# A change to a kernel

A Trainium2 kernel in raw Bass. Each change is traced through the code before it is run; then its result is given, and at the end why.

## The inputs

From the reference program:

~~~python
D_MODEL = 1024
BATCH = 1
SEQ = 256
DEPTH = 2
N_MIXERS = 2
N_MLSTM = (DEPTH + 1) // 2
N_HGRN = DEPTH // 2
CHUNK = 64
M_HEADS = 8
M_DV = D_MODEL // M_HEADS
M_DQK = M_DV // 2
M_QK = M_HEADS * M_DQK
M_V = M_HEADS * M_DV
M_PROJ = 2 * M_QK + 2 * M_V + 2 * M_HEADS
CONV_K = 4
IGATE_CAP = 15.0
HG_EXPAND = 128
HG_HEADS = D_MODEL // HG_EXPAND
HG_DK = HG_EXPAND
HG_DV = D_MODEL // HG_HEADS
HG_PROJ = 2 * HG_HEADS * HG_DK + 2 * D_MODEL
D_FF = 2816
N_EXPERTS = 8
TOP_K = 2
D_FF_EXPERT = D_FF // 2
EPS = 1e-6
NEG = -1e30
F_FLOOR = 1e-30
DEPTH_2 = 1
MEM_LEN = 256
MOBA_HEADS = 8
MOBA_HEAD_DIM = 64
MOBA_BLOCK = 256
MOBA_TOPK = 3
FOX_HEADS = 8
FOX_HEAD_DIM = 64
MEM_HEADS = 4
MEM_HEAD_DIM = 128
Q_BLOCK = 128
ROPE_THETA = 500000.0
ROPE_FRACTION_DIV = 4
N_BRANCHES = 3
D_FF_2 = ((-((-8 * D_MODEL) // 3)) + 255) // 256 * 256
NORM_EPS = 1e-6
MOBA_WIDTH = MOBA_HEADS * MOBA_HEAD_DIM
FOX_WIDTH = FOX_HEADS * FOX_HEAD_DIM
MEM_WIDTH = MEM_HEADS * MEM_HEAD_DIM
def setup_inputs(seed=0):
    out = dict(first_inputs(seed))
    for name, value in second_inputs(seed + 1).items():
        if name != "x":
            out[name + "_2"] = value
    return out
def setup_inputs(seed=0):
    import zlib
    import numpy as np
    out = dict(_drawn_inputs(seed))
    spreads = {}
    factors = {'norm1_w': 3.685,
     'norm2_w': 2.859,
     'm_i_bias': 8.0,
     'm_conv_b': 8.0,
     'm_norm_w': 6.537,
     'h_norm_w': 4.588,
     'g_q_moba_2': 4.199,
     'g_k_moba_2': 5.651,
     'g_q_fox_2': 4.697,
     'g_k_fox_2': 4.615,
     'g_q_mem_2': 8.0,
     'g_k_mem_2': 8.0,
     'g_mem_2': 5.847,
     'b_forget_2': 32.272}
    for name, (base, spread) in spreads.items():
        noise = np.random.default_rng([zlib.crc32(name.encode()), seed]).standard_normal(out[name].shape)
        drawn = base * np.exp(spread * noise) if base else spread * noise
        out[name] = jnp.asarray(drawn.astype(out[name].dtype))
    for name, factor in factors.items():
        out[name] = (out[name] * factor).astype(out[name].dtype)
    return out
~~~

## The kernel

This version passes the check below. Parts that the changes do not touch are left out, as marked.

~~~python
from contextlib import ExitStack
import numpy as np
import concourse.bass as bass
from concourse import mybir
SEQ, D = 256, 1024
KT = D // 128
TT = SEQ // 128
M_HEADS, M_DQK, M_DV = 8, 64, 128
M_QK, M_V = M_HEADS * M_DQK, M_HEADS * M_DV
H_HEADS, H_D = 8, 128
D_FF, N_EXPERTS = 2816, 8
D_GROUP = D_FF // 2
# ... lines 13 to 19 left out
N_RAW_E = 6
UNIT = 2048
LEVELS = 7
# ... lines 23 to 29 stand in the diff
NORMED = ((0, 0, A_D, 0, 0), (1, A_D, A_D, 0, 1), (3, 2 * A_D, A_D, 1, 0), (4, 3 * A_D, A_D, 1, 1),
          (6, 4 * A_D, C_D, 2, 0), (None, 4 * A_D + C_D, C_D, 2, 1))
N_NORMED = len(NORMED)
PAIR_HEADS = 2 + 2 + 1 + 2 + 2 + 1 + 2 + 1
PAIR_FFN = PAIR_HEADS + 2 + 1 + 2 + 2
PAIR_LEVELS = PAIR_FFN + 16 + 2 + 2
PAIR_MOE = PAIR_LEVELS + 2 + 2 + 1 + 2 + 1 + 2
# ... lines 37 to 63 left out
FEATURE_TPS = (2, 4, 6, 8, 10, 12, 20, 22)
QK_TPS = FEATURE_TPS[-2] - 7
FEATURE_PAIRS = (2, PAIR_HEADS + 1, PAIR_FFN - 1, PAIR_LEVELS - 1,
# ... lines 67 to 96 left out
def shape_constants():
    c = np.zeros((128, C_COLS), np.float32)
    c[:, C_ID:C_ID + 128] = np.eye(128)
    row, col = np.arange(128)[:, None], np.arange(128)[None, :]
# ... lines 101 to 103 left out
    half = rot // 2
# ... lines 105 to 115 left out
    c[:, C_RANK:C_RANK + 8] = 8 - np.arange(8)
    for lev in range(LEVELS):
# ... lines 118 to 124 stand in the diff
    ALU, ACT, AX = mybir.AluOpType, mybir.ActivationFunctionType, mybir.AxisListType
    ctx = ExitStack()
    with ctx:
        ctx.enter_context(nc.allow_non_contiguous_dma(reason="small parameters"))
        def sb(name, shape, dt=fp):
            return ctx.enter_context(nc.sbuf_tensor(name, shape, dt))
        def sem(name):
            return ctx.enter_context(nc.semaphore(name))
# ... lines 133 to 135 left out
        X = sb("X", [128, TT, D])
        AHL = sb("AHL", [128, KT, 2, SEQ], fr)
        AH, AL = AHL[:, :, 0, :], AHL[:, :, 1, :]
        HH = sb("HH", [128, 12, SEQ], fr)
        HL = sb("HL", [128, 12, SEQ], fr)
        acc = sb("acc", [128, 3, UNIT])
        GB = sb("GB", [128, 2, D])
        cst = sb("cst", [128, C_COLS])
# ... lines 144 to 149 stand in the diff
        cond = sb("cond", [128, KT])
        wsm = sb("wsm", [128, KT, 88])
        gains = sb("gains", [128, 4 * A_D + 2 * C_D])
        col = sb("col", [128, 304])
        crowded = sb("crowded", [128, 1], i32)
        with ExitStack() as plain:
            AF = plain.enter_context(nc.sbuf_tensor("AF", [128, KT, SEQ], fp))
            TS = plain.enter_context(nc.sbuf_tensor("TS", [128, TT, D], fp))
            Z = plain.enter_context(nc.sbuf_tensor("Z", [128, 10240], fp))
        t_high = sb("t_high", [128, TT, D], fr)
        t_low = sb("t_low", [128, TT, D], fr)
# ... lines 161 to 163 left out
        ps = ctx.enter_context(nc.psum_tensor("ps", [128, 8, 512], fp))
# ... lines 165 to 172 left out
        lgt = col[:, 136:152].rearrange("p (i e) -> p i e", i=TT)
        oh = col[:, 152:184].rearrange("p (w i e) -> p w i e", w=2, i=TT)
        lg2 = col[:, 184:200].rearrange("p (i e) -> p i e", i=TT)
        io8 = col[:, 200:208]
        mm2 = col[:, 208:224].rearrange("p (w i) -> p w i", w=8)
        scl = col[:, 224:232]
        slot_of = col[:, 272:292].rearrange("p (i e) -> p i e", i=TT)
        slot_cur = col[:, 292:296].rearrange("p (i x) -> p i x", i=TT)
        gate_cur = col[:, 296:300].rearrange("p (i x) -> p i x", i=TT)
        crowd_f = col[:, 300:301]
# ... lines 183 to 191 left out
        ps_free = sem("ps_free")
# ... lines 193 to 203 left out
        ts_ready, tp_done, a_ready = sem("ts_ready"), sem("tp_done"), sem("a_ready")
        small_mm = sem("small_mm")
# ... lines 206 to 210 left out
        h_act, h_vec, f_set, u_free = sem("h_act"), sem("h_vec"), sem("f_set"), sem("u_free")
        l_kq, l_mm, l_free = sem("l_kq"), sem("l_mm"), [sem("l_free0"), sem("l_free1")]
# ... lines 213 to 218 stand in the diff
        tokens_set, crowd_set = sem("tokens_set"), sem("crowd_set")
        pick_set, place_tp, place_set = sem("pick_set"), sem("place_tp"), sem("place_set")
        e_gather, e_high, e_in = sem("e_gather"), sem("e_high"), sem("e_in")
# ... lines 222 to 227 stand in the diff
                                                        sem("t_tp"), sem("t_pt"), sem("t_o"), sem("t_y"))
        g_tanh = sem("g_tanh")
# ... lines 230 to 233 left out
        qk = Z[:, 0:2048].rearrange("p (k t) -> p k t", k=KT)
# ... lines 235 to 246 left out
        def h_decay(j, c):
# ... lines 248 to 250 left out
            base = 2048 - (4096 >> j)
            return hb[:, base + c * n:base + (c + 1) * n]
        Y = tok(Z[:, 0:2048])
        sil = Z[:, 2048:3072].rearrange("p (b n) -> p b n", b=2)
        hid = Z[:, 3072:4096].rearrange("p (b n) -> p b n", b=2)
        fwb = GB[:, 0, :]
        late_sums = Z[:, 0:2048]
        e_hid = acc[:, 1, :].rearrange("p (b j n) -> p b j n", b=2, j=TT)
# ... lines 259 to 265 stand in the diff
        FIRST_BANK = 6
        raw_ffn = raw_at[0:N_RAW] + [Z[:, 4096 + UNIT * i:4096 + UNIT * (i + 1)] for i in range(3)]
        qkv = Z[:, 0:7168].rearrange("p (j i n) -> p j i n", j=7, i=TT)
        mkv = Z[:, 7168:9216].rearrange("p (j i n) -> p j i n", j=2, i=TT)
        prb = Z[:, 9216:10240].rearrange("p (b n) -> p b n", b=2)
# ... lines 271 to 290 left out
        class Walk:
# ... lines 292 to 313 left out
            def next_pair(self):
                p, b = self.pair, self.pb
                self.pair, self.pb = p + 1, (b + 1) % 4
                return p, 2 * b
# ... lines 318 to 330 left out
        LEAD = 2
# ... lines 332 to 336 left out
        def _(sp):
# ... lines 338 to 384 left out
            def half(w, names, e, side=lambda j: None):
# ... lines 386 to 458 left out
            sp.dma_start(out_rows[:, :, 0:512], X[:, :, 0:512]).then_inc(out_done, 16)
            for i in range(TT):
                sp.wait_ge(out_ready, i + 2)
                sp.dma_start(out_rows[:, i, 512:D], X[:, i, 512:D]).then_inc(out_done, 16)
            sp.wait_ge(out_done, 48)
        @block.gpsimd
        def _(pool):
            pool.memset(ones[:, :], 1.0).then_inc(ones_set, 1)
            pool.wait_ge(columns_in, 16)
            pool.tensor_copy(wsm[:, :, 32:40], wsm[:, :, 8:16]).then_inc(columns_set, 1)
# ... lines 469 to 471 left out
            pool.memset(Y, 0.0).then_inc(sum_clear, 1)
        @block.scalar
        def _(act):
            steps = [0]
            def link(ins):
                steps[0] += 1
                ins.then_inc(act_step, 1)
                act.wait_ge(act_step, steps[0])
            act.dma_start(cst[:, C_ID:C_ID + 128], t["shape_consts"][:, C_ID:C_ID + 128]).then_inc(cst_in, 16)
# ... lines 481 to 491 left out
            act.dma_start(X[:, :, :], t["x"][0].rearrange("(i p) n -> p i n", p=128)).then_inc(x_in, 16)
# ... lines 493 to 507 left out
            def root(n, c0=0):
# ... lines 509 to 511 left out
            halves_set = [0]
            def second_half(scale, shift=None, split=True):
                n = halves_set[0]
                halves_set[0] += 1
                act.wait_ge(tp_done, FEATURE_TPS[n])
                bank = 2 * (FEATURE_PAIRS[n] % 4)
                for k in range(4):
                    src = ps[:, bank + k // 2, SEQ * (k % 2):SEQ * (k % 2) + SEQ]
                    if shift is None:
                        ins = act.activation(AF[:, 4 + k, :], src, ACT.Identity, scale=scale[:, 4 + k:5 + k])
                    else:
                        ins = act.activation(AF[:, 4 + k, :], src, ACT.Identity, bias=shift[:, 4 + k:5 + k],
                                             scale=scale[:, 4 + k:5 + k])
                if split:
# ... lines 526 to 531 stand in the diff
                for q in qs:
                    act.wait_ge(tp_done, FEATURE_TPS[n] - 1 + q)
                    bank = 2 * ((FEATURE_PAIRS[n] - 1 + q) % 4)
                    for k in range(4):
                        kk = 4 * q + k
                        act.activation(AH[:, kk, :], ps[:, bank + k // 2, SEQ * (k % 2):SEQ * (k % 2) + SEQ], ACT.Identity,
                                       scale=scale if isinstance(scale, float) else scale[:, kk:kk + 1]).then_inc(f_high, 1)
# ... lines 539 to 603 left out
            def memory_high(bank, q):
                for k in range(4):
                    kk = 4 * q + k
                    ins = act.activation(AH[:, kk, :], ps[:, bank + k // 2, SEQ * (k % 2):SEQ * (k % 2) + SEQ], ACT.Identity,
                                         scale=vec[:, V_GMEM + kk:V_GMEM + kk + 1])
# ... lines 609 to 618 left out
            def expert(v, e, tiles, last=False):
                first = v.unit - LEAD
# ... lines 621 to 660 left out
            def two_experts(v, e, last=False):
                first = v.unit - LEAD
# ... lines 663 to 781 left out
            for slot in range(M_HEADS + 1):
                if slot in (3, 7):
                    output_gate(slot // 4)
                if slot < M_HEADS:
# ... lines 786 to 790 left out
                    act.activation(em[:, h % 2, 256:384], ps[:, bank, 256:384], ACT.Exp, bias=gcol[:, 1, h:h + 1],
                                   scale=-1.0).then_inc(m_exp, 1)
# ... lines 793 to 854 left out
            def forget_out(c):
# ... lines 856 to 863 left out
                for k in range(4 * c, 4 * c + 4):
                    one = slice(SEQ * k, SEQ * k + SEQ)
                    ins = act.activation(flatA[:, one], flatA[:, one], ACT.Identity, bias=lbc[:, k:k + 1],
                                         scale=lbc[:, 8 + k:9 + k])
# ... lines 868 to 905 left out
            def normed_high(c):
# ... lines 907 to 909 left out
                for k in range(4):
                    kk = 4 * c + k
                    act.activation(HH[:, kk, :], ps[:, bank + k // 2, SEQ * (k % 2):SEQ * (k % 2) + SEQ], ACT.Identity,
                                   scale=vec[:, V_HNORM + kk:V_HNORM + kk + 1]).then_inc(n_high, 1)
# ... lines 914 to 948 left out
            root(8, 8)
# ... lines 950 to 952 left out
            h_hi(19)
            w.depth = N_RAW_E
# ... lines 955 to 961 stand in the diff
                bank = 2 * ((PAIR_MOE - 5 + i) % 4)
                act.activation(t_high[:, i, :].rearrange("p (b n) -> p b n", b=2), ps[:, bank:bank + 2, :], ACT.Copy)\
                   .then_inc(t_split, 1)
            act.wait_ge(g_vec, 3)
# ... lines 966 to 973 stand in the diff
                    expert(w.after_groups(e, E_PAIRS), e, tiles)
                expert(w.after_groups(N_EXPERTS - 1, E_PAIRS), N_EXPERTS - 1, tiles, True)
            with act.If(crowd > 0):
# ... lines 977 to 985 left out
            def memory_out(c):
# ... lines 987 to 989 left out
                act.sem_inc(ps_free, 1)
# ... lines 991 to 1011 left out
            def block_out(j):
# ... lines 1013 to 1015 left out
                act.sem_inc(ps_free, 1)
            def transposed_out(n):
                b, which = NORMED[n][3:5]
                act.wait_ge(tp_done, QK_TPS + n)
# ... lines 1020 to 1023 left out
                act.sem_inc(ps_free, 1)
# ... lines 1025 to 1029 left out
            def fox_rows():
                act.wait_ge(fcum_set, 1)
                for h in range(A_HEADS):
                    ins = act.activation(fox_l[:, h, :], fcum, ACT.Identity, bias=cst[:, C_FOX + 10 + h:C_FOX + 11 + h],
                                         scale=cst[:, C_FOX + 2 + h:C_FOX + 3 + h])
                ins.then_inc(fox_set, 1)
            for j in range(7):
                hi(w)
                if j == 1:
                    act.wait_ge(g_vec, 4)
                    link(act.activation(frow[:, 2, :], frow[:, 1, :], ACT.Exp, scale=-1.0))
                    act.activation(frow[:, 2, :], frow[:, 2, :], ACT.Ln, bias=1.0).then_inc(g_act, 1)
# ... lines 1042 to 1052 left out
            def exponential(gh):
# ... lines 1054 to 1058 left out
                for k, (c0, n) in enumerate(((0, n0), (n0, 256))):
                    ins = act.activation(prb[:, gh % 2, c0:c0 + n], ps[:, bank, c0:c0 + n], ACT.Exp,
                                         bias=nmx[:, 2 * (gh % 2) + k:2 * (gh % 2) + k + 1], scale=dh ** -0.5,
                                         accum_out=rsum[:, 2 * (gh % 2) + k:2 * (gh % 2) + k + 1])
                ins.then_inc(t_exp, 1)
            def gate(u):
# ... lines 1065 to 1069 left out
                act.sem_inc(ps_free, 1)
# ... lines 1071 to 1090 left out
        def _(pe):
            w = Walk()
            stage = [0]
            def pair(w):
                p, bank = w.next_pair()
                at_least(pe, ps_free, p - 3)
                return bank
# ... lines 1098 to 1101 left out
            inputs, halves_in = [0], [0]
            def input_half(q):
                if halves_in[0] < 2 * inputs[0] and q == halves_in[0] % 2:
                    halves_in[0] += 1
                    pe.wait_ge(a_ready, halves_in[0])
            def t_unit(w, bank, n=256, between=lambda: None):
# ... lines 1108 to 1111 left out
                for f in range(n // 128):
# ... lines 1113 to 1115 left out
                        ins = three(ps[:, bank, SEQ * f:SEQ * (f + 1)], wh[:, k, 128 * f:128 * (f + 1)],
                                    wl[:, k, 128 * f:128 * (f + 1)], AH[:, k, :], AL[:, k, :], k == 0, k == KT - 1)
# ... lines 1118 to 1123 stand in the diff
                wh = whi[:, h, 0:KT * n].rearrange("p (k n) -> p k n", k=KT)
                wl = wlo[:, h, 0:KT * n].rearrange("p (k n) -> p k n", k=KT)
                for f in range(n // 128):
                    cut = slice(128 * f, 128 * (f + 1))
# ... lines 1128 to 1156 left out
            def keep_busy(w, n, bank=None):
                if bank is None:
                    at_least(pe, ps_free, w.pair - 3)
                    bank = 2 * w.pb
                for _ in range(n):
                    pe.matmul(ps[:, bank, 0:SEQ], ident, ones[:, :], start=True, stop=True)
            def transposes(w, before=0):
                stage[0] += 1
                keep_busy(w, before)
                for q in range(2):
                    pe.wait_ge(ts_ready, 2 * stage[0] - 1 + q)
# ... lines 1168 to 1172 left out
                    ins.then_inc(tp_done, 1)
            def new_input(whole=False):
                inputs[0] += 1
                if whole:
                    halves_in[0] = 2 * inputs[0]
                    pe.wait_ge(a_ready, halves_in[0])
# ... lines 1179 to 1611 left out
                    m_unit(w, out_banks[c], k0, 4, KT, HH, HL, by_tile=c == 1 and k0 == 4)
                    h_steps(16 + 2 * (k0 // 4) + c, 1)
# ... lines 1614 to 1667 stand in the diff
                expert(w.after_groups(N_EXPERTS - 1, E_PAIRS), N_EXPERTS - 1, tiles, True)
            with pe.If(crowd > 0):
# ... lines 1670 to 1682 left out
            def mixed_transposes(q):
                pe.wait_ge(ts_ready, 2 * stage[0] - 1 + q)
# ... lines 1685 to 1689 left out
                ins.then_inc(tp_done, 1)
# ... lines 1691 to 1694 left out
            def qk_transposes(n):
# ... lines 1696 to 1702 left out
                ins.then_inc(tp_done, 1)
            assert w.pair == PAIR_QKV
            for j in range(7):
# ... lines 1706 to 1710 left out
                if j == 0:
# ... lines 1712 to 1716 left out
                    ins.then_inc(small_mm, 1)
# ... lines 1718 to 1822 left out
            for q in range(2):
# ... lines 1824 to 1828 left out
                ins.then_inc(tp_done, 1)
# ... lines 1830 to 1840 left out
        def _(dve):
            steps = [0]
            def link_count(n):
                dve.sem_inc(vec_step, n)
            def link(ins):
                steps[0] = steps[0] + 1
                ins.then_inc(vec_step, 1)
                dve.wait_ge(vec_step, steps[0])
            def both(ins, s, n):
                ins.then_inc(s, 1)
                dve.wait_ge(s, n)
            def free(w, ins):
                w.next_pair()
                ins.then_inc(ps_free, 1)
                dve.wait_ge(ps_free, w.pair)
            def bank_of(w):
                return 2 * w.pb
            def lo(w, n=UNIT):
                s, _ = w.next_raw()
                u, h = w.next_unit()
                dve.wait_ge(w_hi, u + 1)
                dve.tensor_tensor(wlo[:, h, 0:n], w.at[s][:, 0:n], whi[:, h, 0:n].bitcast(fp), ALU.subtract)\
                   .then_inc(w_lo, 1)
# ... lines 1864 to 1888 left out
            def root(n, width, c0=0, first=None, whole=True):
                root_begin(n, width, c0, first)
                root_end(n, c0, whole)
            def root_begin(n, width, c0, first=None):
# ... lines 1893 to 1898 left out
                counts["root"] += 1
            def root_end(n, c0, whole=True):
                m, y, s = ms[:, c0:c0 + n], rs[:, c0:c0 + n], nt[:, c0:c0 + n]
                dve.wait_ge(root_out, counts["root"])
                link(dve.tensor_tensor(s, y, y, ALU.mult))
                link(dve.tensor_tensor(s, s, m, ALU.mult))
# ... lines 1905 to 1911 stand in the diff
                if by_parts:
                    first = nt[:, 2:4]
                    link(dve.tensor_scalar(first, ss[:, 0:2], 1.0 / D, EPS, ALU.mult, ALU.add))
                    counts["sq"] += 2
                    dve.wait_ge(sq_done, counts["sq"])
                    root(2, D, first=first, whole=whole)
# ... lines 1918 to 1927 left out
            def features_low(w, scale, qs=(0, 1), frees=(1, 1)):
                for q in qs:
                    counts["tp"] += 1
                    bank = bank_of(w)
                    for k in range(4):
                        kk = 4 * q + k
                        dve.wait_ge(f_high, counts["high"] + 2 * (k // 2) + 2)
# ... lines 1935 to 1938 left out
                    ins.then_inc(a_ready, 1)
                    counts["a"] += 1
                    dve.wait_ge(a_ready, counts["a"])
                    w.next_pair()
                    if frees[q]:
                        dve.sem_inc(ps_free, frees[q])
# ... lines 1945 to 1947 left out
            def to_features(w, scale, shift=None, split=True):
                for q in range(2):
                    counts["tp"] += 1
                    if q:
                        counts["half"] += 1
                        counts["set"] += 1
                        dve.wait_ge(half_set, counts["set"])
                        assert w.pair == FEATURE_PAIRS[counts["half"] - 1]
                        w.next_pair()
                        dve.sem_inc(ps_free, 1)
                        if split:
                            dve.tensor_tensor(AL[:, 4:8, :], AF[:, 4:8, :], AH[:, 4:8, :].bitcast(fp), ALU.subtract)\
                               .then_inc(a_ready, 1)
                            counts["a"] += 1
                        continue
                    dve.wait_ge(tp_done, counts["tp"])
                    bank = bank_of(w)
                    for k in range(4):
                        kk = 4 * q + k
                        src = ps[:, bank + k // 2, SEQ * (k % 2):SEQ * (k % 2) + SEQ]
                        if shift is None:
                            ins = dve.tensor_scalar(AF[:, kk, :], src, scale[:, kk:kk + 1], None, ALU.mult)
                        else:
                            ins = dve.tensor_scalar(AF[:, kk, :], src, scale[:, kk:kk + 1], shift[:, kk:kk + 1],
                                                    ALU.mult, ALU.add)
                    free(w, ins)
                    if not split:
                        continue
                    half_ = slice(4 * q, 4 * q + 4)
                    link(dve.tensor_copy(AH[:, half_, :], AF[:, half_, :]))
                    dve.tensor_tensor(AL[:, half_, :], AF[:, half_, :], AH[:, half_, :].bitcast(fp), ALU.subtract)\
                       .then_inc(a_ready, 1)
                    counts["a"] += 1
                if not split:
                    dve.sem_inc(a_ready, 2)
                    counts["a"] += 2
                dve.wait_ge(a_ready, counts["a"])
# ... lines 1985 to 2357 left out
            def heads_norm(c):
# ... lines 2359 to 2361 left out
                for i in range(TT):
                    half = TS[:, i, 512 * c:512 * c + 512].rearrange("p (h n) -> p h n", h=4)
# ... lines 2364 to 2453 left out
            dve.sem_inc(heads_done, 1)
# ... lines 2455 to 2463 left out
            columns_out(1)
            gates_out(1)
# ... lines 2466 to 2482 stand in the diff
            for which, src in ((0, lgt), (1, lg2)):
                link(dve.tensor_reduce(mm2[:, which, :], src, AX.X, ALU.max))
                link(dve.tensor_tensor(oh[:, which], src, over(mm2[:, which, :]), ALU.is_equal))
                link(dve.tensor_tensor(oh[:, which], oh[:, which], rank, ALU.mult))
                link(dve.tensor_reduce(mm2[:, 7, :], oh[:, which], AX.X, ALU.max))
# ... lines 2488 to 2510 stand in the diff
                for i in range(TT):
                    ins = dve.tensor_scalar(chosen[:, i, 0:128 * tiles], numbers[:, 0:128 * tiles], slot_cur[:, i, 0:1],
                                            None, ALU.is_equal)
                ins.then_inc(pick_set, 1)
            def choose_two(e):
                link(dve.tensor_copy(slot_cur, slot_of[:, :, bass.ds(2 * e, 2)]))
# ... lines 2517 to 2533 left out
            def memory_norm(j, at=(12, 13)):
                m, y, s = ms[:, 0:2], rs[:, 0:2], nt[:, 0:2]
                if j == 8:
                    counts["sq"] += 2
                    dve.wait_ge(sq_done, counts["sq"])
# ... lines 2539 to 2541 left out
                if j == 11:
                    dve.wait_ge(root_out, counts["root"])
# ... lines 2544 to 2565 left out
            def expert_low(v, n, tiles, last=False):
                for q in range(2):
                    dve.wait_ge(e_high, n + q + 1)
                    low, high = (a[:, 4 * q:4 * q + 4, 0:128 * tiles] for a in (AL, AH))
                    if last:
                        memory_low(bank_of(v), q)
                    else:
                        dve.tensor_tensor(low, features_of(bank_of(v), 4, tiles), high.bitcast(fp), ALU.subtract).then_inc(e_in, 1)
                    v.next_pair()
                    if last:
                        dve.wait_ge(kv_in, q + 1)
                    else:
                        dve.wait_ge(e_in, n + q + 1)
                    dve.sem_inc(ps_free, 1)
            def expert(v, e, tiles, last=False):
                first = v.unit - LEAD
                def product(c):
                    dve.wait_ge(e_silu, 3 * e + c + 1)
                    dve.wait_ge(w_used, first + 4 * c + 4)
# ... lines 2585 to 2591 left out
                    dve.sem_inc(ps_free, 2)
                def split(c):
# ... lines 2594 to 2651 left out
            def two_experts(v, e, last=False):
                first = v.unit - LEAD
                banks = [2 * ((v.pb + i) % 4) for i in range(E_PAIRS_2)]
                def product(x, c):
                    dve.wait_ge(e_silu, 6 * e + 3 * x + c + 1)
                    dve.wait_ge(w_used, first + 18 * x + 4 * c + 4)
# ... lines 2658 to 2661 left out
                    dve.sem_inc(ps_free, 2 if (x, c) == (1, 0) else 1)
                def split(x, c):
# ... lines 2664 to 2669 left out
                    if c != 1:
                        dve.sem_inc(ps_free, 2 if c == 0 else 1)
                def output_low(x, c):
# ... lines 2673 to 2677 left out
                    dve.sem_inc(ps_free, 1)
# ... lines 2679 to 2686 left out
                def next_low(q):
                    dve.wait_ge(e_high, 2 * e + 2 + q + 1)
                    if last:
                        memory_low(banks[E_GATHER[q]], q)
                        dve.wait_ge(kv_in, q + 1)
                        dve.sem_inc(ps_free, 1)
                        return
                    low, high = (a[:, 4 * q:4 * q + 4, :] for a in (AL, AH))
# ... lines 2695 to 2697 left out
                    dve.sem_inc(ps_free, 1)
                for x in range(2):
                    for j in range(LEAD, 18 + LEAD):
# ... lines 2701 to 2708 left out
                        if x == 0 and j == 3:
                            dve.wait_ge(place_set, e + 1)
                            dve.sem_inc(ps_free, 1)
# ... lines 2712 to 2734 left out
                                next_low(1)
                if not last:
# ... lines 2737 to 2743 stand in the diff
            link(dve.reciprocal(mm2[:, 5, :], mm2[:, 4, :]))
            link(dve.tensor_tensor(mm2[:, 6, :], mm2[:, 5, :], mm2[:, 3, :], ALU.mult))
# ... lines 2746 to 2755 stand in the diff
            def one_expert(e, last=False):
                steps[0] = base + e * LINKS
                dve.wait_ge(ps_free, w.pair + e * E_PAIRS)
                expert(w.after_groups(e, E_PAIRS), e, TT, last)
            def one_pair(e, last=False):
                steps[0] = base + e * LINKS
# ... lines 2762 to 2778 left out
            dve.tensor_tensor(X[:, :, 0:512], X[:, :, 0:512], Y[:, :, 0:512], ALU.add).then_inc(x_ready, 1)
            for i in range(TT):
                link(dve.tensor_tensor(Y[:, i, 512:D], Y[:, i, 512:D], GB[:, 1, 512:D], ALU.mult))
                dve.tensor_tensor(X[:, i, 512:D], X[:, i, 512:D], Y[:, i, 512:D], ALU.add).then_inc(x_ready, 1)
# ... lines 2783 to 2795 left out
            w.next_pair(), w.next_pair()
            lo(w)
            features_low(w, vec[:, V_GMIX:V_GMIX + 8], frees=(0, 2))
            dve.wait_ge(late_small, 11 * 16)
            link(dve.tensor_copy(fox_w_high, wsm[:, :, 48:88]))
            dve.tensor_tensor(fox_w_low, wsm[:, :, 48:88], fox_w_high.bitcast(fp), ALU.subtract).then_inc(fox_w_set, 1)
# ... lines 2802 to 2808 stand in the diff
            def forget_sums():
                dve.wait_ge(g_act, 4)
                link(dve.scalar_tensor_tensor(frow[:, 1, :], frow[:, 0, :], 0.0, frow[:, 2, :], ALU.min, ALU.subtract))
                link(dve.memset(fcum, 0.0))
                link(dve.tensor_tensor_scan(frow[:, 3, :], ones[0:40, :], frow[:, 1, :], 0.0, ALU.mult, ALU.add))
# ... lines 2814 to 2821 left out
            def norm_block(n):
                blk, g0, dh = NORMED[n][:3]
                counts["sq"] += 1
                dve.wait_ge(sq_done, counts["sq"])
                nh = 512 // dh
                a = (mkv[:, 0] if blk is None else qkv[:, blk]).rearrange("p i (h d) -> p i h d", d=dh)
                sq = GB[:, 0, :].rearrange("p (g d) -> p g d", d=dh)
# ... lines 2829 to 2966 left out
~~~

## The check

Each version is built for the chip and then run in the instruction-level simulator with its race detector on. The run must end, and the outputs must be finite and agree with the reference within bounds. A version can fail by a data race, a semaphore race, a deadlock, NaN or inf, wrong values, a read of memory that it has not written, or a refusal by the build. The simulator fills memory that was never written with NaN and refuses most reads of bytes that still belong to an earlier tile.

## Change 1, to the kernel above

~~~diff
--- before.py
+++ after.py
@@ -23,7 +23,8 @@
 V_NORM1, V_NORM2, V_C, V_CONVW, V_CONVB, V_MNORM, V_LB, V_HNORM, V_GMIX, V_GMEM, V_GFFN = \
     0, 16, 32, 40, 72, 80, 88, 96, 104, 112, 120
 C_ID, C_CAUSAL, C_CAUSALT, C_COS, C_SIN, C_FOX, C_RANK, C_LEVEL = 0, 128, 256, 384, 400, 416, 434, 448
-C_COLS = C_LEVEL + (LEVELS + 1) * 128
+C_PICK = C_LEVEL + (LEVELS + 1) * 128
+C_COLS = C_PICK + 8
 BRANCHES = ((0, A_HEADS, A_D, True, False), (A_HEADS, A_HEADS, A_D, True, True),
             (2 * A_HEADS, C_HEADS, C_D, False, False))
 QKV_ORDER = (0, 1, 3, 4, 6, 2, 5)
@@ -118,7 +119,8 @@
         b = 64 >> lev
         ok = (row // (2 * b) == col // (2 * b)) & (row % (2 * b) < b) & (col % (2 * b) >= b)
         c[:, C_LEVEL + 128 * lev:C_LEVEL + 128 * (lev + 1)] = ok
-    c[:, C_LEVEL + 128 * LEVELS:] = row == col
+    c[:, C_LEVEL + 128 * LEVELS:C_PICK] = row == col
+    c[:, C_PICK:C_PICK + 8] = row % 32 == np.arange(8)[None, :]
     return c
 def build(nc, t, out):
     fp, fr, bf, i32 = mybir.dt.float32, mybir.dt.float32r, mybir.dt.bfloat16, mybir.dt.int32
@@ -144,6 +146,9 @@
         ones = sb("ones", [128, SEQ])
         identb = sb("identb", [128, 128], bf)
         maskb = sb("maskb", [128, 2, 128], bf)
+        uptob = sb("uptob", [128, 128], bf)
+        onesb = sb("onesb", [128, 128], bf)
+        choiceb = sb("choiceb", [128, TT, 8], bf)
         vec = sb("vec", [128, 128])
         adab = sb("adab", [128, 96])
         mod = sb("mod", [128, 4, KT])
@@ -213,6 +218,7 @@
         n_ts, n_high, h_ready = sem("n_ts"), sem("n_high"), sem("h_ready")
         mem_in, sum_clear, fox_w_set = sem("mem_in"), sem("sum_clear"), sem("fox_w_set")
         half_set, hn_half, mod_set = sem("half_set"), sem("hn_half"), sem("mod_set")
+        dve_first, act_first = sem("dve_first"), sem("act_first")
         head_out = sem("head_out")
         tile_low, kv_in = sem("tile_low"), sem("kv_in")
         at_clear = sem("at_clear")
@@ -222,6 +228,7 @@
         e_silu, e_prod, e_tp, e_hidden = sem("e_silu"), sem("e_prod"), sem("e_tp"), sem("e_hidden")
         e_set, e_low, e_back = sem("e_set"), sem("e_low"), sem("e_back")
         e_hh, t_split, t_back = sem("e_hh"), sem("t_split"), sem("t_back")
+        parts_set = sem("parts_set")
         fcum_set, qk_ready, qk_set = sem("fcum_set"), sem("qk_ready"), sem("qk_set")
         fox_set = sem("fox_set")
         t_s, t_max, t_exp, t_p, t_tp, t_pt, t_o, t_y = (sem("t_s"), sem("t_max"), sem("t_exp"), sem("t_p"),
@@ -259,7 +266,7 @@
         e_out_h, e_out_l = tok(z_back[:, 0:2048]), tok(z_back[:, 2048:4096])
         chosen, place = tok(z_back[:, 4096:4608]), tok(z_back[:, 4608:5120])
         numbers = Z[:, 4096:4352]
-        upto = Z[:, 4352:4480]
+        logit_parts = Z[:, 4352:4608]
         raw_at = [raw[:, i, :] for i in range(N_RAW)] + [acc[:, 0, :], acc[:, 2, :], Z[:, 2048:4096]]
         first_at = [acc[:, 0, :], acc[:, 1, :], acc[:, 2, :], Z[:, 0:2048], Z[:, 4352:6400], Z[:, 6400:8448]]
         first_rows = Z[:, 8448:8960]
@@ -526,6 +533,15 @@
                     link(ins)
                     ins = act.activation(AH[:, 4:8, :], AF[:, 4:8, :], ACT.Copy)
                 ins.then_inc(half_set, 1)
+            def router_features(scale, shift):
+                n = halves_set[0]
+                halves_set[0] += 1
+                for q in range(2):
+                    act.wait_ge(tp_done, FEATURE_TPS[n] - 1 + q)
+                    bank = 2 * ((FEATURE_PAIRS[n] - 1 + q) % 4) + 1
+                    for k in (4 * q + 2, 4 * q + 3):
+                        act.activation(AF[:, k, :], ps[:, bank, SEQ * (k % 2):SEQ * (k % 2) + SEQ], ACT.Identity,
+                                       bias=shift[:, k:k + 1], scale=scale[:, k:k + 1]).then_inc(act_first, 1)
             def features_high(scale, qs=(0, 1)):
                 n = halves_set[0]
                 halves_set[0] += qs[-1]
@@ -955,7 +971,7 @@
             his(w, LEAD)
             first_squares(2)
             second_squares(2)
-            second_half(scl, mod[:, 2, :], split=False)
+            router_features(scl, mod[:, 2, :])
             act.dma_start(fwb, t["final_norm_w"].rearrange("(o n) -> o n", o=1).to_broadcast([128, D])).then_inc(late_in, 16)
             for i in range(TT):
                 act.wait_ge(t_back, i + 1)
@@ -966,8 +982,9 @@
             act.activation(mm2[:, 3, :], mm2[:, 2, :], ACT.Exp).then_inc(g_act, 1)
             act.wait_ge(crowd_set, 1)
             crowd = act.value_load(crowded[0:1, 0:1], min_val=0, max_val=1)
-            w.pair, w.pb = PAIR_MOE - 2, (PAIR_MOE - 2) % 4
+            w.pair, w.pb = PAIR_MOE - 3, (PAIR_MOE - 3) % 4
             expert_input(w, 0, TT)
+            w.next_pair()
             w.pair = PAIR_MOE
             def experts(tiles):
                 with act.Fori(0, N_EXPERTS - 1) as e:
@@ -1118,6 +1135,7 @@
                     if f == 0:
                         between()
                 ins.then_inc(w_used, 1)
+            early = [0]
             def t_unit_halves(w, bank, n):
                 u, h = w.next_unit()
                 pe.wait_ge(w_lo, u + 1)
@@ -1614,54 +1632,65 @@
             for n in (0, 1):
                 pe.wait_ge(l_free[n], (len(H_STEPS) + 1 - n) // 2)
             transposes(w, 11)
-            keep_busy(w, 4)
-            new_input(whole=True)
+            inputs[0] += 1
+            halves_in[0] = 2 * inputs[0]
             pe.wait_ge(late_small, 11 * 16)
-            bank = pair(w)
-            for i in range(TT):
-                for k in range(KT):
-                    ins = pe.matmul(ps[:, bank, 8 * i:8 * i + 8], AF[:, k, 128 * i:128 * (i + 1)], wsm[:, k, 40:48],
-                                    start=k == 0, stop=k == KT - 1)
+            logit_bank = pair(w)
+            base = early[0]
+            early[0] += 4
+            for n, k in enumerate((0, 2, 1, 3, 4, 6, 5, 7)):
+                pe.wait_ge(act_first if k % 4 > 1 else dve_first, base + 2 * (k // 4) + k % 2 + 1)
+                r = 32 * (n % 4)
+                ins = pe.matmul(ps[r:r + 32, logit_bank, 0:SEQ], wsm[:, k, 40:72], AF[:, k, :], start=n < 4, stop=n >= 4)
             ins.then_inc(small_mm, 1)
             back_banks = pair(w), pair(w)
-            for q, i in ((0, 0), (0, 1), (1, 0), (1, 1)):
+            def back_transposes(q, i):
                 for k in range(4 * q, 4 * q + 4):
                     ins = pe.transpose(ps[:, back_banks[i] + q, 128 * (k % 4):128 * (k % 4) + 128],
                                        AF[:, k, 128 * i:128 * (i + 1)], ident)
-                if q:
-                    ins.then_inc(t_back, 1)
+                return ins
+            back_transposes(0, 0)
+            back_transposes(0, 1)
+            pe.wait_ge(parts_set, 1)
+            for i in range(TT):
+                ins = pe.matmul(ps[:, logit_bank + 1, 8 * i:8 * i + 8], logit_parts[:, 128 * i:128 * (i + 1)],
+                                cst[:, C_PICK:C_PICK + 8], start=True, stop=True)
+            ins.then_inc(small_mm, 1)
+            back_transposes(1, 0).then_inc(t_back, 1)
+            back_transposes(1, 1).then_inc(t_back, 1)
+            keep_busy(w, 4)
             pe.wait_ge(tokens_set, 1)
-            bank = pair(w)
             for i in range(TT):
                 if i:
-                    pe.matmul(ps[:, bank, 8:16], ones[:, 0:128], lg2[:, 0, :], start=True, stop=False)
-                pe.matmul(ps[:, bank, 8 * i:8 * i + 8], upto, lg2[:, i, :], start=i == 0, stop=True)
+                    pe.matmul(ps[:, logit_bank, 8:16], onesb[:, :], choiceb[:, 0, :], start=True, stop=False)
+                pe.matmul(ps[:, logit_bank, 8 * i:8 * i + 8], uptob[:, :], choiceb[:, i, :], start=i == 0, stop=True)
             for i in range(TT):
-                ins = pe.matmul(ps[:, bank, 16:24], ones[:, 0:128], lg2[:, i, :], start=i == 0, stop=i == TT - 1)
+                ins = pe.matmul(ps[:, logit_bank, 16:24], onesb[:, :], choiceb[:, i, :], start=i == 0, stop=i == TT - 1)
             ins.then_inc(small_mm, 1)
             keep_busy(w, 4)
             pe.wait_ge(crowd_set, 1)
             crowd = pe.value_load(crowded[0:1, 0:1], min_val=0, max_val=1)
             pe.wait_ge(pick_set, 1)
-            gather_banks = pair(w), pair(w)
-            def gather_tile(q, k, i):
-                o = ps[:, gather_banks[q] + k // 2, SEQ * (k % 2):SEQ * (k % 2) + SEQ]
-                cut = slice(512 * q + 128 * k, 512 * q + 128 * (k + 1))
-                pe.matmul(o, t_high[:, i, cut], chosen[:, i, :], start=i == 0, stop=False)
-                return pe.matmul(o, t_low[:, i, cut], chosen[:, i, :], start=False, stop=i == TT - 1)
-            for i in range(TT):
-                if i:
-                    pe.wait_ge(tile_low, 1)
-                for q in range(2):
-                    for k in (0, 2):
-                        gather_tile(q, k, i)
+            pe.wait_ge(t_split, TT)
+            gather_banks = []
             for q in range(2):
-                for k in (1, 3):
-                    gather_tile(q, k, 0)
-                    ins = gather_tile(q, k, 1)
+                gather_banks.append(pair(w))
+                for k in range(4):
+                    o = ps[:, gather_banks[q] + k // 2, SEQ * (k % 2):SEQ * (k % 2) + SEQ]
+                    for i in range(TT):
+                        pe.matmul(o, t_high[:, i, 512 * q + 128 * k:512 * q + 128 * (k + 1)], chosen[:, i, :],
+                                  start=k % 2 == 0 and i == 0, stop=False, skip_group_check=True)
+            for q in range(2):
+                for i in range(TT):
+                    if q == 0:
+                        pe.wait_ge(tile_low, i + 1)
+                    for k in range(4):
+                        o = ps[:, gather_banks[q] + k // 2, SEQ * (k % 2):SEQ * (k % 2) + SEQ]
+                        ins = pe.matmul(o, t_low[:, i, 512 * q + 128 * k:512 * q + 128 * (k + 1)], chosen[:, i, :],
+                                        start=False, stop=i == TT - 1, skip_group_check=True)
                 ins.then_inc(e_gather, 1)
+            w.next_pair()
             assert w.pair == PAIR_MOE
-            keep_busy(w, 3)
             def experts(tiles):
                 with pe.Fori(0, N_EXPERTS - 1) as e:
                     expert(w.after_groups(e, E_PAIRS), e, tiles)
@@ -1905,7 +1934,7 @@
                 link(dve.tensor_scalar(s, s, -0.5, 1.5, ALU.mult, ALU.add))
                 if whole:
                     link(dve.tensor_tensor(y, y, s, ALU.mult))
-            counts = dict(half=0, set=0, high=0, root=0, sq=0, ts=0, tp=0, a=0)
+            counts = dict(half=0, set=0, high=0, first=0, root=0, sq=0, ts=0, tp=0, a=0)
             def row_scales(by_parts, whole=True):
                 counts["sq"] += 2
                 dve.wait_ge(sq_done, counts["sq"])
@@ -2466,17 +2495,34 @@
             first_out = w.unit - 4
             w.depth = N_RAW_E
             lo(w)
+            dve.tensor_scalar(uptob[:, :], cst[:, C_CAUSALT:C_CAUSALT + 128], 0.0, None, ALU.is_equal)
+            dve.tensor_copy(onesb[:, :], ones[:, 0:128])
+            dve.tensor_tensor_scan(numbers, ones[:, :], ones[:, :], 0.0, ALU.mult, ALU.add)
+            dve.memset(slot_of, 0.0)
             out_matrix(w, first_out, 4)
             norm_scale(mod[:, 3, :], vec[:, V_NORM2 + 8:V_NORM2 + 16])
             normalise(X, True)
-            to_features(w, scl, mod[:, 2, :], split=False)
-            dve.tensor_scalar(upto, cst[:, C_CAUSALT:C_CAUSALT + 128], 0.0, None, ALU.is_equal)
-            dve.tensor_tensor_scan(numbers, ones[:, :], ones[:, :], 0.0, ALU.mult, ALU.add)
-            dve.memset(slot_of, 0.0)
-            lo(w)
+            assert w.pair == FEATURE_PAIRS[counts["half"]] - 1
+            stage = counts["half"]
+            counts["half"] += 1
+            for q in range(2):
+                counts["tp"] += 1
+                dve.wait_ge(tp_done, FEATURE_TPS[stage] - 1 + q)
+                for k in (4 * q, 4 * q + 1):
+                    dve.tensor_scalar(AF[:, k, :], ps[:, 2 * ((w.pb + q) % 4), SEQ * (k % 2):SEQ * (k % 2) + SEQ],
+                                      scl[:, k:k + 1], mod[:, 2, k:k + 1], ALU.mult, ALU.add).then_inc(dve_first, 1)
+            counts["first"] += 4
+            counts["a"] += 2
+            dve.wait_ge(dve_first, counts["first"])
+            dve.wait_ge(act_first, counts["first"])
+            w.next_pair(), w.next_pair()
+            dve.sem_inc(ps_free, 2)
+            dve.sem_inc(a_ready, 2)
             dve.wait_ge(small_mm, 2)
             bank = bank_of(w)
-            free(w, dve.tensor_copy(lgt, ps[:, bank, 0:16].rearrange("p (i e) -> p i e", i=TT)))
+            dve.tensor_copy(logit_parts, ps[:, bank, 0:SEQ]).then_inc(parts_set, 1)
+            dve.wait_ge(small_mm, 3)
+            link(dve.tensor_copy(lgt, ps[:, bank + 1, 0:16].rearrange("p (i e) -> p i e", i=TT)))
             def over(a):
                 return a.rearrange("p (i o) -> p i o", o=1).to_broadcast([128, TT, N_EXPERTS])
             rank = cst[:, C_RANK:C_RANK + 8].rearrange("p (o e) -> p o e", o=1).to_broadcast([128, TT, N_EXPERTS])
@@ -2488,23 +2534,18 @@
                 link(dve.tensor_tensor(oh[:, which], rank, over(mm2[:, 7, :]), ALU.is_equal))
                 if which == 0:
                     link(dve.scalar_tensor_tensor(lg2, oh[:, 0], -BIG, lgt, ALU.mult, ALU.add))
-            both(dve.tensor_tensor(lg2, oh[:, 0], oh[:, 1], ALU.add), tokens_set, 1)
+            both(dve.tensor_tensor(choiceb[:, :, :], oh[:, 0], oh[:, 1], ALU.add), tokens_set, 1)
             dve.tensor_tensor(mm2[:, 2, :], mm2[:, 1, :], mm2[:, 0, :], ALU.subtract).then_inc(g_vec, 1)
             def tokens_low(i, bank):
                 dve.wait_ge(t_split, i + 1)
                 return dve.tensor_tensor(t_low[:, i, :].rearrange("p (b n) -> p b n", b=2), ps[:, bank:bank + 2, :],
                                          t_high[:, i, :].bitcast(fp).rearrange("p (b n) -> p b n", b=2), ALU.subtract)
-            free(w, tokens_low(0, bank_of(w)))
-            second_tile = bank_of(w)
-            w.next_pair()
-            dve.wait_ge(small_mm, 3)
-            bank = bank_of(w)
-            dve.tensor_tensor(slot_of[:, :, 0:8], ps[:, bank, 0:16].rearrange("p (i e) -> p i e", i=TT), lg2, ALU.mult)
-            w.next_pair()
-            dve.tensor_reduce(mm2[:, 0, 0:1], ps[:, bank, 16:24], AX.X, ALU.max).then_inc(ps_free, 1)
-            dve.wait_ge(ps_free, w.pair - 1)
-            both(dve.tensor_scalar(crowded[:, :], mm2[:, 0, 0:1], 128.0, None, ALU.is_gt), crowd_set, 1)
-            link(dve.tensor_scalar(crowd_f, mm2[:, 0, 0:1], 128.0, None, ALU.is_gt))
+            dve.wait_ge(small_mm, 4)
+            dve.tensor_tensor(slot_of[:, :, 0:8], ps[:, bank, 0:16].rearrange("p (i e) -> p i e", i=TT), choiceb[:, :, :],
+                              ALU.mult)
+            free(w, dve.tensor_reduce(mm2[:, 6, 0:1], ps[:, bank, 16:24], AX.X, ALU.max))
+            both(dve.tensor_scalar(crowded[:, :], mm2[:, 6, 0:1], 128.0, None, ALU.is_gt), crowd_set, 1)
+            link(dve.tensor_scalar(crowd_f, mm2[:, 6, 0:1], 128.0, None, ALU.is_gt))
             def choose(e, tiles):
                 cut = slice(e, e + 1) if isinstance(e, int) else bass.ds(e, 1)
                 link(dve.tensor_copy(slot_cur[:, :, 0:1], slot_of[:, :, cut]))
@@ -2737,7 +2778,16 @@
                     next_low(1)
                     add_back(1, 1)
             choose_first()
-            both(tokens_low(1, second_tile), tile_low, 1)
+            for i in range(TT):
+                both(tokens_low(i, bank_of(w)), tile_low, i + 1)
+                w.next_pair()
+                dve.sem_inc(ps_free, 1)
+            lo(w)
+            dve.wait_ge(sum_clear, 1)
+            dve.wait_ge(crowd_set, 1)
+            crowd = dve.value_load(crowded[0:1, 0:1], min_val=0, max_val=1)
+            expert_low(w, 0, TT)
+            w.next_pair()
             dve.sem_inc(ps_free, 1)
             dve.wait_ge(g_act, 3)
             link(dve.tensor_scalar(mm2[:, 4, :], mm2[:, 3, :], 1.0, None, ALU.add))
@@ -2746,10 +2796,6 @@
             link(dve.tensor_tensor(lgt, oh[:, 0], over(mm2[:, 5, :]), ALU.mult))
             link(dve.tensor_tensor(lg2, oh[:, 1], over(mm2[:, 6, :]), ALU.mult))
             link(dve.tensor_tensor(gates[:, :, 0:8], lgt, lg2, ALU.add))
-            dve.wait_ge(sum_clear, 1)
-            dve.wait_ge(crowd_set, 1)
-            crowd = dve.value_load(crowded[0:1, 0:1], min_val=0, max_val=1)
-            expert_low(w, 0, TT)
             assert w.pair == PAIR_MOE
             LINKS = 2
             base, before = steps[0], dict(counts)
@@ -2802,7 +2848,7 @@
             lo(w)
             def forget_first():
                 dve.wait_ge(late_small, 11 * 16)
-                dve.wait_ge(small_mm, 4)
+                dve.wait_ge(small_mm, 5)
                 bank = bank_of(w)
                 free(w, dve.tensor_scalar(frow[:, 0, :], ps[0:40, bank, 0:SEQ], bias8[0:40, 3:4], None, ALU.add))
                 both(dve.scalar_tensor_tensor(frow[:, 1, :], frow[:, 0, :], -1.0, frow[:, 0, :], ALU.mult, ALU.max), g_vec, 4)
~~~

### Trace

1. Hunks in order.
- `C_PICK` adds 8 columns to `cst`, a 0/1 matrix `row % 32 == e`.
- SBUF: `uptob`, `onesb`, `choiceb` in bf16. Semaphores: `dve_first`, `act_first`, `parts_set`. `upto` gives way to `logit_parts = Z[:, 4352:4608]`.
- ACT: `router_features` replaces `second_half(..., split=False)`. The walk is set to `PAIR_MOE - 3`, with an extra `next_pair`.
- PE: logits in four 32-partition strips, a pick matmul, bf16 counts, and a gather in high then low phases.
- DVE: the constants move before `out_matrix`; features are split with ACT; `logit_parts` and `choiceb` are written; `tokens_low`, `lo(w)` and `expert_low` are reordered.
- The later `small_mm` wait goes from 4 to 5.

2. Space. Growth is 32 + 256 + 256 + 32 = 576 bytes per partition. The printed allocations, with the alias group AF, TS and Z counted once, come to 154,660 bytes after the change. `raw`, `whi` and `wlo` are in left-out lines, so the total cannot be formed. Nothing printed exceeds the limit.

3. Features. Write M for `PAIR_MOE`. The transposes use pairs M-8 and M-7. DVE handles k = 0, 1, 4, 5 in bank `2 * ((w.pb + q) % 4)`; ACT handles k = 2, 3, 6, 7 in that bank + 1. Do the two engines share a bank? For q = 0, DVE reads the even bank and ACT the odd one, and q = 1 repeats this one pair later. Banks are disjoint. Both wait for `FEATURE_TPS[n] - 1 + q`, the right transpose half. `scl` is written by `norm_scale` before `normalise`, whose `ts_ready` precedes `tp_done`, so ACT sees it.

4. Counts of that stage. `half_set` loses one ACT increment, and DVE does not raise `counts["set"]`: matched. `a_ready` still gains 2, and `halves_in` is set to `2 * inputs[0]`. Pairs M-8 and M-7 are freed by `dve.sem_inc(ps_free, 2)`, after waits of 4 on both `dve_first` and `act_first`.

5. Logits, order k = 0, 2, 1, 3, 4, 6, 5, 7. Waits: k=0 dve 1; k=2 act 1; k=1 dve 2; k=3 act 2; k=4 dve 3; k=6 act 3; k=5 dve 4; k=7 act 4. Each matches the engine that wrote that k. Strips: r=0 gets k 0 and 4; 32 gets 2 and 6; 64 gets 1 and 5; 96 gets 3 and 7. Could the start at r=32 erase the strip at r=0? The Trainium skill's PSUM page says a first matmul clears bits only in the quadrants it writes, so each 32-row strip is independent. Output partitions 0, 32, 64 and 96 are legal column tiles.

6. The stationary slice `wsm[:, k, 40:72]` takes 8 router columns and the first 24 of the columns 48:88. Could those be unwritten? PE waits `late_small` 176, and that same count guards the later DVE read of `wsm[:, :, 48:88]`. All 128 rows of the bank are written, so `logit_parts` has no NaN. The pick sums rows e, 32+e, 64+e and 96+e, which is exactly the sum over all k; other rows multiply 0. The `cst` load beyond column 128 is in left-out lines; nothing printed limits it short of `C_COLS`.

7. Logit pair M-6. DVE reads the even bank after `small_mm` 2 and raises `parts_set`; PE writes the odd bank; DVE reads that after `small_mm` 3. PE writes counts into the even bank after `tokens_set`, which follows both reads. Increments are logits 2, pick 3, counts 4 and fox 5, and every printed wait agrees.

8. Counts. Columns 0:8 form one complete group; 8:16 starts with `onesb` and adds `uptob`; 16:24 starts and adds. Each later start comes after the former group is finished, and clears bits, not data. Operands are bf16 on both sides holding 0 and 1, accumulated in fp32, so they are exact. `slot_of` reads one PSUM and one SBUF tensor, which is legal.

9. Aliases. `plain` closes before `t_high` and `t_low` are allocated, so `t_high` can lie over AF and `t_low` over TS. Does ACT overwrite AF while PE reads it? `t_high[:, 0]` covers k 0..3 and waits `t_back` 1, raised by `back_transposes(1, 0)`, after both q = 0 calls and all logits. `t_high[:, 1]` covers k 4..7 and waits 2, after `(1, 1)`. Matmuls complete in program order by the skill's TensorE page. This closes. TS was last read by the transposes, which DVE waited for.

10. Pair order. PE takes logit M-6, back M-5 and M-4, gather M-3 and M-2, dummy M-1. M-5 needs `ps_free` M-8, M-4 needs M-7, M-3 needs M-6 (the two feature frees), and M-2 needs M-5 (the `free` after the reduce). DVE never waits for PE's gather before that free. Both `keep_busy(w, 4)` calls use the even bank of M-3, whose former owner M-7 is free at M-6. No cycle shows.

11. Gather flags. In each bank k even, i = 0 starts; i = 1 adds; k odd, i = 0 has start False. Would it add to old data? The even start cleared the whole bank's bits and set only columns 0:256, so columns 256:512 are overwritten, then added to. The low phase has no start and adds everywhere. `tile_low` 1 and 2 guard both tiles, and `t_split` TT guards the high ones. `skip_group_check=True` covers the interleaving.

12. Consumers. ACT starts `expert_input` at M-3. DVE after `free` is at M-5; two `tokens_low` give M-3, `expert_low` gives M-1, and the dummy gives M. `ps_free` follows as M-5, M-3, M-1, M. The assertion holds and `one_expert(0)` finds its M. While ACT reads M-3, PE fills M-2: different banks.

13. Moved DVE work. `numbers` (Z 4096:4352) and `slot_of` are now written before `out_matrix`. Is Z still in use? `heads_done` is incremented earlier in DVE order, and the out projection reads HH and HL. Z's raw slot in this phase is 2048:4096, below `numbers`. Other readers would be in left-out lines; none printed conflicts. `logit_parts` reaches 4608 where `upto` ended at 4480; `z_back`'s base is left out, but its expert outputs come later than the short life of `logit_parts`.

14. Moved `lo(w)`. Its total is unchanged. It now follows the wait for `small_mm`, which needs `late_small`. Could `late_small` be held behind the raw slot this frees? With depth 6 that slot serves a unit well ahead, but the SP lines are left out; no cycle is shown.

15. `mm2[:, 6, 0:1]` is read by `crowded` and `crowd_f` before the linked rewrite of row 6. `mm2[:, 0]` is no longer overwritten. `lg2` no longer carries the choice, and the printed count readers now use `choiceb`.

16. Weighing. No printed line gives a fault. The riskiest new access is the odd-k gather matmul without a start, closed by the even-k start that clears its bank. Next are four strips open in one bank, closed by the quadrant rule. Residual doubt is the space total, unseen Z users and the group check. The forecast is a pass.

Verdict before the run: it passes the check (chance of passing: 79 in 100).

### Result

The version passed the check. It also gave the right result on a Trainium2 chip.

## Why change 1 passed

A near version failed with a data race:

~~~text
RaceCondition: Single-core race (core 0)
READ(t_high) without proper synchronization with prior op WRITE(t_high) which is Activation instruction #283, but this READ is only synchronized with Activation instructions through #281.
Prior Instruction I-1261 : ACT Activation wait:S[t_back]>=1 out=[dt.float32r@t_high_set:[[2048, 128], [1, 1024]]] in=[dt.float32@ps_set+1024:[[4096, 128], [1, 1024]], 0, 1, 0] func=ActivationFunctionType.Copy  update:S[t_split]++1
[cut]
~~~

From that version to this one:

~~~diff
--- before.py
+++ after.py
@@ -1672,4 +1672,5 @@
             crowd = pe.value_load(crowded[0:1, 0:1], min_val=0, max_val=1)
             pe.wait_ge(pick_set, 1)
+            pe.wait_ge(t_split, TT)
             gather_banks = []
             for q in range(2):
~~~

The gather matmul on PE reads `t_high[:, i, ...]`, which ACT copies from PSUM with `.then_inc(t_split, 1)` per tile. The weak place is the order between those two engines.

In the kernel before the change, DVE ran `tokens_low(0, ...)`, with its `dve.wait_ge(t_split, i + 1)`, before `choose_first()`. So `pick_set` also vouched for tile 0, and `tile_low` for tile 1. This change moves the tile 0 `tokens_low` call after `choose_first()`, where the tile 1 call already stood. `pick_set` then says nothing about ACT's copies, and the high phase runs before the `tile_low` waits. Only `pe.wait_ge(t_split, TT)` keeps it right: 2 means both copies are complete.

The near version lacks exactly that line. Its message names a READ of `t_high` against ACT instruction #283, `wait:S[t_back]>=1 ... update:S[t_split]++1`, which is the tile 0 copy; the reader was synchronized only through #281. The reader is cut off; likely it is the first gather matmul. `pe.wait_ge(crowd_set, 1)` gives no help, since DVE raises it without waiting for `t_split`.

The deciding rule comes from the code and the message. The skill's overview supports it: engines run in parallel and only semaphores order them. The near version on a chip: not run.

The trace in hindsight. Step 11 decided it: "`t_split` TT guards the high ones". It gave the line but did not note that `pick_set` had lost its cover for tile 0 when `tokens_low(0, ...)` moved; step 16 ranked the odd-k start flags as riskier.

Recounts hold: 576 bytes of growth, the eight waits of step 5, pairs M-8 to M-1, and `small_mm` 2, 3, 4, 5.

Left-out lines or guesses carried step 2 (sizes of `raw`, `whi`, `wlo`), step 6 (load of `cst` past column 128), step 13 (other users of Z) and step 14 (SP's loads). The pass settles space, the group check and these for the simulator run; the separate chip run gave the right result.

To carry over. When a consumer engine's wait on one producer also covered a second engine's write through that producer's own earlier wait, and the change moves that earlier wait later, check that the consumer is still ordered, for every tile it reads, after the second engine's write, for example by a wait on the second engine's semaphore or on an increment that the producer raises after the moved wait.
